# Dilated attention: softmax weights normalised before the transpose, and the value product formed channel-major in PSUM

A Trainium2 kernel in Tile, reviewed for correctness before it was run.

## The reference

~~~python
import jax, jax.numpy as jnp
from jax import lax
import numpy as np
D_MODEL = 2048
BATCH = 1
SEQ = 256
DEPTH = 2
MIX_WIDTH = D_MODEL
N_MIXERS = 4
GROUP_WIDTH = MIX_WIDTH // N_MIXERS
GMLP_CHUNK = 128
GMLP_GROUPS = 8
GMLP_GROUP_DIM = GROUP_WIDTH // GMLP_GROUPS
DIFF_HEAD_DIM = 64
DIFF_HEADS = GROUP_WIDTH // (2 * DIFF_HEAD_DIM)
ATTN_BLOCK = 128
DIL_HEAD_DIM = 64
DIL_HEADS = GROUP_WIDTH // DIL_HEAD_DIM
DIL_PATTERNS = ((128, 1), (512, 4), (2048, 16))
CONV_WIDTH = 31
CONV_CH = GROUP_WIDTH
D_FF = 4 * D_MODEL
N_IN_SPLITS = 10
IN_WIDTH = N_IN_SPLITS * GROUP_WIDTH
N_ALIBI_HEADS = DIFF_HEADS + DIL_HEADS
NORM_EPS = 1e-6
kernel_name = "hybrid_parallel_gmlp_diffattn_dilated_conformer"
def rmsnorm(x, g):
    xf = x.astype(jnp.float32)
    y = xf * lax.rsqrt(jnp.mean(xf * xf, axis=-1, keepdims=True) + NORM_EPS)
    return (y * g.astype(jnp.float32)).astype(x.dtype)
def layernorm_noparam(x):
    xf = x.astype(jnp.float32)
    mu = jnp.mean(xf, axis=-1, keepdims=True)
    xc = xf - mu
    y = xc * lax.rsqrt(jnp.mean(xc * xc, axis=-1, keepdims=True) + NORM_EPS)
    return y.astype(x.dtype)
def alibi_slopes():
    i = jnp.arange(1, N_ALIBI_HEADS + 1, dtype=jnp.float32)
    s = 2.0 ** (-8.0 * i / N_ALIBI_HEADS)
    diff_idx = np.arange(0, N_ALIBI_HEADS, 3)
    dil_idx = np.array([j for j in range(N_ALIBI_HEADS) if j % 3 != 0])
    return s[diff_idx], s[dil_idx]
def gmlp_mixer(u, v, w_s, b_s):
    B, S, _ = u.shape
    u = jax.nn.gelu(u)
    v = layernorm_noparam(jax.nn.gelu(v))
    nc = S // GMLP_CHUNK
    vc = v.reshape(B, nc, GMLP_CHUNK, GMLP_GROUPS, GMLP_GROUP_DIM)
    causal = jnp.tril(jnp.ones((GMLP_CHUNK, GMLP_CHUNK), dtype=bool))
    w = jnp.where(causal[None], w_s, jnp.zeros_like(w_s))
    z = jnp.einsum('gts,bcsgd->bctgd', w, vc) + b_s.T[None, None, :, :, None]
    return u * z.reshape(B, S, GROUP_WIDTH)
def diff_attention(q, k, v, lam, lam_init, subln_g, slopes):
    B, S = q.shape[:2]
    nb = S // ATTN_BLOCK
    scale = DIFF_HEAD_DIM ** -0.5
    key_pos = jnp.arange(S)
    qb = q.reshape(B, nb, ATTN_BLOCK, DIFF_HEADS, 2, DIFF_HEAD_DIM).transpose(1, 0, 2, 3, 4, 5)
    def block(args):
        qi, start = args
        s = jnp.einsum('bqhcd,bkhcd->bhcqk', qi, k).astype(jnp.float32) * scale
        dist = (start + jnp.arange(ATTN_BLOCK))[:, None] - key_pos[None, :]
        bias = -slopes[:, None, None, None] * dist.astype(jnp.float32)
        s = jnp.where(dist >= 0, s + bias, -jnp.inf)
        p = jax.nn.softmax(s, axis=-1)
        a = p[:, :, 0] - lam * p[:, :, 1]
        return jnp.einsum('bhqk,bkhe->bqhe', a.astype(v.dtype), v)
    o = lax.map(block, (qb, jnp.arange(nb) * ATTN_BLOCK))
    o = o.transpose(1, 0, 2, 3, 4).reshape(B, S, DIFF_HEADS, 2 * DIFF_HEAD_DIM)
    o = rmsnorm(o, subln_g) * (1.0 - lam_init)
    return o.reshape(B, S, GROUP_WIDTH)
def dilated_attention(q, k, v, slopes):
    B, S, H, dh = q.shape
    scale = dh ** -0.5
    results = []
    for window, dil in DIL_PATTERNS:
        n = window // dil
        seg = n * dil
        sp = -(-S // seg) * seg
        nb = sp // seg
        def to_classes(t):
            t = jnp.pad(t, ((0, 0), (0, sp - S), (0, 0), (0, 0)))
            t = t.reshape(B, sp // dil, dil, H, dh).transpose(0, 2, 3, 1, 4)
            return t.reshape(B, dil, H, nb, n, dh)
        def with_prev(t):
            prev = jnp.pad(t, ((0, 0), (0, 0), (0, 0), (1, 0), (0, 0), (0, 0)))[:, :, :, :-1]
            return jnp.concatenate([prev, t], axis=4)
        def from_classes(t):
            e = t.shape[-1]
            t = t.reshape(B, dil, H, sp // dil, e).transpose(0, 3, 1, 2, 4).reshape(B, sp, H, e)
            return t[:, :S]
        qc = to_classes(q)
        kb = with_prev(to_classes(k))
        vb = with_prev(to_classes(v))
        s = jnp.einsum('brhcqd,brhckd->brhcqk', qc, kb).astype(jnp.float32) * scale
        step = n + jnp.arange(n)[:, None] - jnp.arange(2 * n)[None, :]
        has_key = (jnp.arange(nb)[:, None, None] > 0) | (jnp.arange(2 * n)[None, None, :] >= n)
        valid = (step >= 0) & (step <= n) & has_key
        bias = -slopes[:, None, None, None] * (step * dil).astype(jnp.float32)
        s = jnp.where(valid, s + bias, -jnp.inf)
        m = jnp.max(s, axis=-1, keepdims=True)
        p = jnp.exp(s - m)
        l = jnp.sum(p, axis=-1, keepdims=True)
        o = jnp.einsum('brhcqk,brhckd->brhcqd', p.astype(v.dtype), vb).astype(jnp.float32)
        results.append((from_classes(m), from_classes(l), from_classes(o)))
    m_all = results[0][0]
    for m_i, _, _ in results[1:]:
        m_all = jnp.maximum(m_all, m_i)
    num = sum(jnp.exp(m_i - m_all) * o_i for m_i, _, o_i in results)
    den = sum(jnp.exp(m_i - m_all) * l_i for m_i, l_i, _ in results)
    return (num / den).astype(q.dtype).reshape(B, S, GROUP_WIDTH)
def conformer_conv(a, gate, w_dw, b_dw, norm_g):
    h = a * jax.nn.sigmoid(gate)
    h = lax.conv_general_dilated(
        h, w_dw[:, None, :].astype(h.dtype), window_strides=(1,), padding=[(CONV_WIDTH - 1, 0)],
        dimension_numbers=('NWC', 'WIO', 'NWC'), feature_group_count=CONV_CH)
    h = rmsnorm(h + b_dw, norm_g)
    return jax.nn.silu(h)
def setup_inputs(seed: int = 0) -> dict:
    key = jax.random.key(seed)
    ks = jax.random.split(key, 20)
    L, f32 = DEPTH, jnp.float32
    nrm = lambda k, shape, scale: jax.random.normal(k, shape, f32) * scale
    gain = lambda k, shape: 1.0 + 0.1 * jax.random.normal(k, shape, f32)
    return {
        "x": jax.random.normal(ks[0], (BATCH, SEQ, D_MODEL), f32),
        "g_mix_pre": gain(ks[1], (L, D_MODEL)),
        "g_mix_post": gain(ks[2], (L, D_MODEL)),
        "w_in": nrm(ks[3], (L, D_MODEL, IN_WIDTH), D_MODEL ** -0.5),
        "gmlp_w": nrm(ks[4], (L, GMLP_GROUPS, GMLP_CHUNK, GMLP_CHUNK), GMLP_CHUNK ** -0.5),
        "gmlp_b": gain(ks[5], (L, GMLP_GROUPS, GMLP_CHUNK)),
        "diff_lam": nrm(ks[6], (L, 4, DIFF_HEAD_DIM), 0.1),
        "diff_subln": gain(ks[7], (L, 2 * DIFF_HEAD_DIM)),
        "conv_w": nrm(ks[8], (L, CONV_WIDTH, CONV_CH), CONV_WIDTH ** -0.5),
        "conv_b": nrm(ks[9], (L, CONV_CH), 0.02),
        "conv_norm": gain(ks[10], (L, CONV_CH)),
        "w_out": nrm(ks[11], (L, MIX_WIDTH, D_MODEL), MIX_WIDTH ** -0.5),
        "g_ffn_pre": gain(ks[12], (L, D_MODEL)),
        "g_ffn_post": gain(ks[13], (L, D_MODEL)),
        "w_ff1": nrm(ks[14], (L, D_MODEL, D_FF), D_MODEL ** -0.5),
        "w_ff2": nrm(ks[15], (L, D_FF, D_MODEL), D_FF ** -0.5),
    }
def reference(x, g_mix_pre, g_mix_post, w_in, gmlp_w, gmlp_b, diff_lam, diff_subln,
              conv_w, conv_b, conv_norm, w_out, g_ffn_pre, g_ffn_post, w_ff1, w_ff2):
    B, S, _ = x.shape
    slopes_diff, slopes_dil = alibi_slopes()
    for li in range(DEPTH):
        h = rmsnorm(x, g_mix_pre[li])
        proj = jnp.einsum('bsd,de->bse', h, w_in[li])
        a_u, a_v, b_q, b_k, b_v, c_q, c_k, c_v, d_a, d_g = jnp.split(proj, N_IN_SPLITS, axis=-1)
        out_a = gmlp_mixer(a_u, a_v, gmlp_w[li], gmlp_b[li])
        lam_init = 0.8 - 0.6 * float(np.exp(-0.3 * li))
        lp = diff_lam[li].astype(jnp.float32)
        lam = jnp.exp(jnp.sum(lp[0] * lp[1])) - jnp.exp(jnp.sum(lp[2] * lp[3])) + lam_init
        out_b = diff_attention(
            b_q.reshape(B, S, DIFF_HEADS, 2, DIFF_HEAD_DIM),
            b_k.reshape(B, S, DIFF_HEADS, 2, DIFF_HEAD_DIM),
            b_v.reshape(B, S, DIFF_HEADS, 2 * DIFF_HEAD_DIM),
            lam, lam_init, diff_subln[li], slopes_diff)
        out_c = dilated_attention(
            c_q.reshape(B, S, DIL_HEADS, DIL_HEAD_DIM),
            c_k.reshape(B, S, DIL_HEADS, DIL_HEAD_DIM),
            c_v.reshape(B, S, DIL_HEADS, DIL_HEAD_DIM),
            slopes_dil)
        out_d = conformer_conv(d_a, d_g, conv_w[li], conv_b[li], conv_norm[li])
        mixed = jnp.concatenate([out_a, out_b, out_c, out_d], axis=-1)
        x = x + rmsnorm(jnp.einsum('bse,ed->bsd', mixed, w_out[li]), g_mix_post[li])
        h = rmsnorm(x, g_ffn_pre[li])
        f = jnp.square(jax.nn.relu(jnp.einsum('bsd,df->bsf', h, w_ff1[li])))
        x = x + rmsnorm(jnp.einsum('bsf,fd->bsd', f, w_ff2[li]), g_ffn_post[li])
    return x
_drawn_inputs = setup_inputs
def setup_inputs(seed=0):
    import zlib
    import numpy as np
    out = dict(_drawn_inputs(seed))
    spreads = {}
    factors = {'conv_b': 2.862}
    for name, (base, spread) in spreads.items():
        noise = np.random.default_rng([zlib.crc32(name.encode()), seed]).standard_normal(out[name].shape)
        drawn = base * np.exp(spread * noise) if base else spread * noise
        out[name] = __import__('jax').numpy.asarray(drawn.astype(out[name].dtype))
    for name, factor in factors.items():
        out[name] = (out[name] * factor).astype(out[name].dtype)
    return out
~~~

## The kernel before

This version passed the check below.

Parts that the change does not touch are left out, as marked.

~~~python
import math
from contextlib import ExitStack
import numpy as np
import concourse.bass as bass
import concourse.tile as tile
from concourse import mybir
from concourse.masks import make_identity
from concourse._compat import with_exitstack
F32 = mybir.dt.float32
F32R = mybir.dt.float32r
BF16 = mybir.dt.bfloat16
AF = mybir.ActivationFunctionType
ALU = mybir.AluOpType
AX = mybir.AxisListType
PSUM = bass.MemoryType.PSUM
P = 128
L = 2
D = 2048
T = 256
GW = 512
FF = 8192
KD = D // P
EPS = 1e-6
TAPS = 31
PAD = TAPS - 1
HALF = 8
N_HEADS_ALL = 12
MASKED = 3.0e38
W_BUFS, H_BUFS, X_BUFS = 3, 6, 2
LAG = 1.5
D_ = 0.13
EARLY = 0.13
HELD = 1
CALM_LAG = 1.0
TURNS = ((0, 0), (0, 1), (0, 2), (1, 0), (1, 1), (1, 2), (0, 3), (1, 3))
SLOPES = 2.0 ** (-8.0 * np.arange(1, N_HEADS_ALL + 1) / N_HEADS_ALL)
DIFF_SLOPES = [float(SLOPES[j]) for j in range(0, N_HEADS_ALL, 3)]
DIL_SLOPES = [float(SLOPES[j]) for j in range(N_HEADS_ALL) if j % 3 != 0]
SCALE = 64 ** -0.5
SLOPE_PAIRS = [(s, s) for s in DIFF_SLOPES] + [tuple(DIL_SLOPES[2 * i : 2 * i + 2]) for i in range(4)]
LAM_INIT = [0.8 - 0.6 * float(np.exp(-0.3 * li)) for li in range(L)]
A_U, A_V, B_Q, B_K, B_V, C_Q, C_K, C_V, D_A, D_G = range(10)
IN_ORDER = []
# ... lines 44 to 55 left out
OUT_GROUPS = (2, 1, 3, 0)
PG_MIX_PRE, PG_FFN_PRE = 0, 16
P_CONV_B, P_CONV_N, P_SUBLN, P_CONV_W = 32, 36, 40, 41
NPAR = P_CONV_W + 4 * TAPS
class Paced:
# ... lines 61 to 63 left out
    def __getattr__(self, name):
        f = getattr(self.engine, name)
        def call(*a, **k):
            start = max(self.t, self.lead.t) if self.lead else self.t
            for x in list(a) + list(k.values()):
                if hasattr(x, "tensor"):
                    start = max(start, self.known(x))
            if name == "activation" and a[2] not in (AF.Copy, AF.Square, self.table):
                start, self.table = start + 1.3, a[2]
            self.t = start + self.cost(name, a)
# ... lines 74 to 97 left out
def trunk_kernel(ctx, tc, xT, xt, wu, par, gpost, gw, gb, lam, ndist, mult, out):
    nc = tc.nc
    ctx.enter_context(tc.manual_schedule())
    const = ctx.enter_context(tc.tile_pool(name="const", bufs=1))
    big = ctx.enter_context(tc.tile_pool(name="big", bufs=1))
    wpool = ctx.enter_context(tc.tile_pool(name="wpool", bufs=W_BUFS))
    hpool = ctx.enter_context(tc.tile_pool(name="hpool", bufs=H_BUFS))
    ev = ctx.enter_context(tc.tile_pool(name="ev", bufs=2))
    st = ctx.enter_context(tc.tile_pool(name="st", bufs=1))
    tiny = ctx.enter_context(tc.tile_pool(name="tiny", bufs=2))
    pacc = ctx.enter_context(tc.tile_pool(name="pacc", bufs=4, space=PSUM))
    psc = ctx.enter_context(tc.tile_pool(name="psc", bufs=1, space=PSUM))
    ptr = ctx.enter_context(tc.tile_pool(name="ptr", bufs=1, space=PSUM))
    po = ctx.enter_context(tc.tile_pool(name="po", bufs=1, space=PSUM))
    tiny.tile([P, 8], F32, tag="even", name="even", bufs=1)
    Paced.written = {}
    G, PE = nc.gpsimd, Paced(nc.tensor, _pe_cost)
    V, S = Paced(nc.vector, _dve_cost, PE), Paced(nc.scalar, _act_cost, PE)
    Q = Paced(nc.sync, _dma_cost, V)
    prm = const.tile([P, L, NPAR], F32, name="prm")
    nc.scalar.dma_start(prm[:, 0, 0:KD], par[:, 0, 0:KD])
    X = big.tile([P, 2, D], F32, name="X")
    ones = const.tile([P, P], F32, name="ones")
    G.memset(ones, 1.0)
    warm = po.tile([P, P], F32, tag="o", name="warm")
    for _ in range(8):
        nc.tensor.matmul(warm, ones, ones, start=True, stop=True)
    epst = const.tile([P, 1], F32, name="epst")
    G.memset(epst, EPS)
    S.activation(tiny.tile([P, 1], F32, tag="pre", name="pre"), epst, AF.Copy)
    nc.gpsimd.dma_start(prm[:, 0, KD:], par[:, 0, KD:])
    nc.gpsimd.dma_start(prm[:, 1, :], par[:, 1, :])
    ndist_sb = const.tile([P, 3 * P], BF16, name="ndist_sb")
    mult_sb = const.tile([P, 3 * P], F32, name="mult_sb")
    ident = const.tile([P, P], F32, name="ident")
    make_identity(nc, ident)
    identb = const.tile([P, P], BF16, name="identb")
    G.tensor_copy(identb, ident)
    nsl = const.tile([P, 8, 2, 2], F32, name="nsl")
    qsc = const.tile([P, 8], F32, name="qsc")
    for pr in range(8):
        for j in range(2):
            s_ = SLOPE_PAIRS[pr][j]
            G.memset(nsl[:, pr, j, :], -s_)
            G.memset(qsc[64 * j : 64 * j + 64, pr : pr + 1], SCALE / s_)
    lamv = const.tile([P, L], F32, name="lamv")
    subg = const.tile([P, L], F32, name="subg")
    bt = const.tile([P, L, 8], F32, name="bt")
    def par_ap(li, c):
        return prm[:, li, c : c + 1]
    def prepare(room):
# ... lines 149 to 151 left out
        ndist_f = ev.tile([P, GW], F32, tag="junk", name="ndist_f", bufs=1)[:, 0 : 3 * P]
# ... lines 153 to 158 left out
        ls = tiny.tile([P, L, 2], F32, tag="ls", name="ls", bufs=1)
        V.reduce_sum(ls, lp, axis=AX.X)
        yield S, V.t + D_
        le = tiny.tile([P, L, 2], F32, tag="le", name="le", bufs=1)
        S.activation(le, ls, AF.Exp)
        yield V, S.t + D_
        for li in range(L):
            V.scalar_tensor_tensor(lamv[:, li : li + 1], le[:, li, 0:1], LAM_INIT[li], le[:, li, 1:2], ALU.add, ALU.subtract)
            V.tensor_scalar(subg[:, li : li + 1], par_ap(li, P_SUBLN), 1.0 - LAM_INIT[li], None, ALU.mult)
    n_units = wu.shape[0]
# ... lines 169 to 171 left out
    def load_one(parts=None):
        u = state["dma"]
        if u not in wt:
            wt[u] = wpool.tile([P, HALF * P], F32, tag="w", name=f"w{u}")
        c = slice(0, HALF * P) if parts is None else halves[parts]
        Q.dma_start(wt[u][:, c], wu[u][:, c])
        state["dma"] += parts != 0
    halves = [slice(j * HALF * P // 2, (j + 1) * HALF * P // 2) for j in range(2)]
    def split_part(j):
        u = state["hi"]
        if j == 0:
            wh[u], wl[u] = [hpool.tile([P, HALF * P], F32R, tag=x, name=f"{x}{u}") for x in "hl"]
            pool_of[u] = hpool
        c = halves[j]
        S.activation(wh[u][:, c], wt[u][:, c], AF.Copy)
        yield
        V.tensor_tensor(wl[u][:, c], wt[u][:, c], wh[u][:, c].bitcast(F32), ALU.subtract)
# ... lines 189 to 195 left out
    def split_hi():
        u = state["hi"]
        pool = room_for(u)
        h = pool.tile([P, HALF * P], F32R, tag="h", name=f"h{u}")
        l = pool.tile([P, HALF * P], F32R, tag="l", name=f"l{u}")
        pool_of[u] = pool
        S.activation(h, wt[u], AF.Copy)
        wh[u], wl[u], hi_at[u] = h, l, S.t
        state["hi"] += 1
# ... lines 205 to 211 left out
    def room_for(u):
        used = list(pool_of.values())
        if used.count(hpool) < H_BUFS:
            return hpool
# ... lines 216 to 235 left out
    def take(name):
        while name in locks:
            yield None, lambda: name not in locks
        locks.add(name)
        yield PE, freed.get(name, 0.0) + D_
    def give(name):
# ... lines 242 to 298 left out
    def later(f, n=1):
# ... lines 300 to 304 left out
        t = PE.t + 0.2
        soon.append(entry(g()))
    def idle():
        return not (soon or front or queue or back or any(ln is not None for ln in lanes))
    def mm_c(ps, u, k, rhs, kk, t=None, parts="hl"):
        w = slice(k * P, (k + 1) * P)
        if t is None and "h" in parts:
            PE.matmul(ps, wh[u][:, w], rhs[:, kk, :], start=kk == 0, stop=False)
# ... lines 313 to 323 left out
    def unit_c(rhs):
        force(lambda: held[0] < 4)
        ps = pacc.tile([P, 2 * T], F32, tag="acc", name=f"acc{unit[0]}")
# ... lines 327 to 338 left out
    def unit_t(xhl, have=None):
        force(lambda: held[0] < 3)
        pss = [pacc.tile([P, GW], F32, tag="acc", name=f"acct{unit[0]}_{t}") for t in range(2)]
        for e in range(8):
# ... lines 343 to 345 left out
            for k in range(2):
                if have is not None:
                    force(lambda: 2 * e + k in have)
                for t in range(2):
                    pump()
                    mm_t(pss[t], u, slice(k * GW, (k + 1) * GW), xhl, 2 * e + k, t)
            done(u)
        return pss
    def units_t(xhl, n, after):
# ... lines 355 to 357 left out
        for t in range(2):
            force(lambda: held[0] < 4)
            ps = pacc.tile([P, n], F32, tag="acc", name=f"accu{units[0]}_{t}")
            for kk in range(KD):
                u, k = units[kk // c], kk % c
                use(u)
                pump()
                mm_t(ps, u, slice(k * n, (k + 1) * n), xhl, kk, t)
                if t == 1 and k == c - 1:
                    done(u)
            later(lambda ps=ps, t=t: after(ps, t))
    def group_c(rhs, have, order, us):
        force(lambda: held[0] < 2 and "sc" not in locks)
        locks.add("sc")
        pss = [pacc.tile([P, 2 * T], F32, tag="acc", name=f"accg{unit[0]}_{j}") for j in range(3)]
        pss.insert(0, psc.tile([P, 2, GW], F32, tag="sc", name=f"accg{unit[0]}_3")[:, 0, :])
        u0 = unit[0]
        unit[0] += 8
        def summed(j):
            u = ev.tile([P, T], F32, tag="us", name="us", bufs=4)
            yield from evac(pss[j], u)
            us.append(u)
            if j == 0:
                give("sc")
# ... lines 382 to 402 left out
    def evac(ps, u):
        r = ev.tile([P, T], F32, tag="evr", name="evr", bufs=2)
        S.activation(r, ps[:, T:], AF.Copy)
        yield V, S.t + D_
        V.tensor_tensor(u, ps[:, 0:T], r, ALU.add)
        yield V, V.t
    def rsqrt(ss, n, shape, tag):
        a = tiny.tile(shape, F32, tag=tag + "a", name=tag + "a")
        V.tensor_scalar(a, ss, 1.0 / n, EPS, ALU.mult, ALU.add)
        yield S, V.t
        s = tiny.tile(shape, F32, tag=tag + "s", name=tag + "s")
        S.activation(s, ss, AF.Sqrt, bias=epst, scale=1.0 / n)
        yield V, S.t + D_
        r0 = tiny.tile(shape, F32, tag=tag + "r", name=tag + "r0")
# ... lines 417 to 422 left out
        r = tiny.tile(shape, F32, tag=tag, name=tag)
        V.scalar_tensor_tensor(r, a, 1.5, r0, ALU.add, ALU.mult)
        return r
    def spread(r, tag):
        yield S, V.t + D_
        dg = ev.tile([P, 2, P], F32, tag="dg", name="dg", bufs=1)
        for t in range(2):
            S.activation(dg[:, t, :], ident, AF.Copy, scale=r[:, t : t + 1])
        yield PE, S.t + D_
        yield from take("sc")
        ps = psc.tile([P, 2, GW], F32, tag="sc", name="spread")[:, 0, 0:T]
# ... lines 434 to 436 left out
        rb = st.tile([P, T], F32, tag=tag, name=tag)
        S.activation(rb, ps, AF.Copy)
        give("sc")
        return rb
    def hi_lo(dst, kk, src, scale=1.0):
        h = dst[:, kk, 0:T]
        S.activation(h, src, AF.Copy, scale=scale)
        yield V, S.t + D_
        if isinstance(scale, float):
            V.tensor_tensor(dst[:, kk, T:], src, h.bitcast(F32), ALU.subtract)
        else:
            V.scalar_tensor_tensor(dst[:, kk, T:], src, scale, h.bitcast(F32), ALU.mult, ALU.subtract)
    def x_square(t, q, sx):
        yield S, 0.0
        junk = ev.tile([P, GW], F32, tag="junk", name="junk", bufs=1)
        S.activation(junk, X[:, t, q * GW : (q + 1) * GW], AF.Square, accum_out=sx[:, t, q : q + 1])
    def x_stats(got, sx=None):
        if sx is None:
            ss = st.tile([P, T], F32, tag="ss", name="ssx")
            for k in range(KD):
                yield S, 0.0
                sq = ss if k == 0 else ev.tile([P, T], F32, tag="sq", name="sq")
                S.activation(sq, x_in[:, k, :], AF.Square)
                if k > 0:
                    yield V, S.t + D_
                    V.tensor_tensor(ss, ss, sq, ALU.add)
            yield PE, V.t + D_
            yield from take("o")
# ... lines 465 to 468 left out
        else:
            yield V, S.t + D_
            s2 = tiny.tile([P, 2], F32, tag="s2", name="s2")
# ... lines 472 to 475 left out
    def token_sums(ss):
        ps = po.tile([P, 2], F32, tag="o", name="sums")
# ... lines 478 to 480 left out
    def x_first(xhl, have):
        for k in range(4, KD):
            yield from hi_lo(xhl, k, x_in[:, k, :], par_ap(0, PG_MIX_PRE + k))
            have[0] = have[1] = (k + 1) // 4
            yield S, 0.0
    def y_rms(t, sy, beside):
        yield V, S.t + D_
        ss, a, s, r0, r = [tiny.tile([P, 1], F32, tag=f"y{j}", name=f"y{j}") for j in range(5)]
        V.reduce_sum(ss, sy[:, t, :], axis=AX.X)
        S.activation(s, ss, AF.Sqrt, bias=epst, scale=1.0 / D)
        V.tensor_scalar(a, ss, -0.5 / D, -0.5 * EPS, ALU.mult, ALU.add)
        beside()
        V.reciprocal(r0, s)
        V.scalar_tensor_tensor(a, a, r0, r0, ALU.mult, ALU.mult)
        V.scalar_tensor_tensor(r, a, 1.5, r0, ALU.add, ALU.mult)
        return r
    def turn(t, r, sx, xhl, li, gcol, have):
        yield None, lambda: True
        if t == 0:
            state["turned"] = 0
        for q in range(4):
            n = TURNS.index((t, q))
            place = sum(e[3] < n for e in front if len(e) > 3)
            front.insert(place, entry(turn_part(t, q, n, r, sx, xhl, li, gcol, have)) + [n])
    def turn_part(t, q, n, r, sx, xhl, li, gcol, have):
        c = slice(q * GW, (q + 1) * GW)
        yield V, 0.0
        V.scalar_tensor_tensor(X[:, t, c], yt[:, t, c], r, X[:, t, c], ALU.mult, ALU.add)
        yield PE, V.t + EARLY
        name, pool = (("tr", ptr), ("o", po))[n % 2]
        yield None, lambda: state["turned"] == n
        yield from take(name)
        state["turned"] += 1
        ps = pool.tile([P, 4, P], F32, tag=name, name="turned")
        for j in range(4):
            PE.transpose(ps[:, j, :], X[:, t, q * GW + j * P : q * GW + (j + 1) * P], ident)
        yield S, PE.t + D_
        for k in range(4 * q, 4 * q + 4):
            S.activation(xhl[:, k, t * P : (t + 1) * P], ps[:, k % 4, :], AF.Copy, scale=par_ap(li, gcol + k))
            yield (S, 0.0) if k % 4 < 3 else (V, S.t + D_)
        for k in range(4 * q, 4 * q + 4):
# ... lines 522 to 525 left out
        have[t] = q + 1
        front.append(entry(x_square(t, q, sx)))
    def finish(t, r):
        yield V, 0.0
        for n in range(4):
            c = slice(GW * n, GW * (n + 1))
            V.scalar_tensor_tensor(X[:, t, c], yt[:, t, c], r, X[:, t, c], ALU.mult, ALU.add)
            Q.dma_start(out[:, t, c], X[:, t, c])
    def y_block(ps, t, c, n, add, sy):
        y = yt[:, t, c]
        if add:
            yield V, 0.0
            V.tensor_tensor(y, ps, y, ALU.add)
            ps = y
            yield S, V.t + D_
        if sy is not None:
            junk = ev.tile([P, GW], F32, tag="junk", name="junk", bufs=1)
            S.activation(junk[:, 0 : c.stop - c.start], ps, AF.Square, accum_out=sy[:, t, n : n + 1])
            if n == 4:
                return ps
            yield V, 0.0
            V.tensor_tensor(y, ps, gpb[:, c], ALU.mult)
        elif not add:
            S.activation(y, ps, AF.Copy)
    def sublayer_end(rhs, first, add, li, gcol, n0=0):
        nonlocal xhl
        sy = tiny.tile([P, 2, 5], F32, tag="sy", name="sy", bufs=1)
        sx = tiny.tile([P, 2, 4], F32, tag="sx", name="sx", bufs=1)
        have, us = [0, 0], []
        pss = first
        for n in range(3):
            if pss is None:
                pss = unit_t(rhs)
            for t in range(2):
                later(lambda ps=pss[t], t=t, n=n: y_block(ps, t, slice(GW * n, GW * (n + 1)), n, add, sy))
            pss = None
        def last_in(ps, t, n):
            c = slice(T * (n + 3), T * (n + 4))
            y = yield from y_block(ps, t, c, n, add, sy)
            if n == 4:
                state["calm"] = state["held"] = state["end"] = li is not None
                r = yield from y_rms(t, sy, lambda: V.tensor_tensor(yt[:, t, c], y, gpb[:, c], ALU.mult))
                g = finish(t, r) if li is None else turn(t, r, sx, xhl, li, gcol, have)
                front.insert(0, entry(g))
        if li is not None:
            xhl = big.tile([P, KD, 2 * T], F32R, tag="xhl", name="xhl")
        units_t(rhs, T, lambda ps, t: last_in(ps, t, 3))
        sqrt_soon()
        units_t(rhs, T, lambda ps, t: last_in(ps, t, 4))
        if li is None:
            force(idle)
            return None, None
        state["calm"] = True
        group_c(xhl, have, ((0, 0), (1, 0), (2, 0), (0, 1), (1, 1), (2, 1), (3, None)), us)
        state["calm"] = state["end"] = False
        return us, sx
    def sqrt_soon():
        t = tiny.tile([P, 1], F32, tag="pre", name="pre")
        S.activation(t, epst, AF.Sqrt)
    def conv_in(a, g):
        yield S, V.t + D_
        S.activation(g, g, AF.Sigmoid)
        yield V, S.t + D_
        h = mx.tile([P, PAD + T], F32, tag="ch", name="ch", bufs=4)
        G.memset(h[:, 0:PAD], 0.0)
        V.tensor_tensor(h[:, PAD:], a, g, ALU.mult)
        return h
    def conv_gen(li, parts, mhl, ready):
        acc = mx.tile([P, 4, T], F32, tag="cacc", name="cacc", bufs=1)
        for pair in range(2):
            yield None, lambda: 2 * pair + 1 in parts
            for j in range(TAPS):
                for i in (2 * pair, 2 * pair + 1):
                    yield V, 0.0
                    w = par_ap(li, P_CONV_W + i * TAPS + j)
                    if j == 0:
                        V.tensor_scalar(acc[:, i, :], parts[i][:, 0:T], w, par_ap(li, P_CONV_B + i), ALU.mult, ALU.add)
                    else:
                        V.scalar_tensor_tensor(acc[:, i, :], parts[i][:, j : j + T], w, acc[:, i, :], ALU.mult, ALU.add)
        yield S, V.t + D_
        ss = st.tile([P, T], F32, tag="ss", name="css")
        S.activation(ss, acc[:, 0, :], AF.Square)
        for i in range(1, 4):
            sq = ev.tile([P, T], F32, tag="sq", name="sq")
            S.activation(sq, acc[:, i, :], AF.Square)
            yield V, S.t + D_
            V.tensor_tensor(ss, ss, sq, ALU.add)
            yield S, 0.0
        yield PE, V.t + D_
        yield from take("o")
        pt_ = token_sums(ss)
        yield V, PE.t + D_
        r = yield from rsqrt(pt_, GW, [P, 2], "rc")
        give("o")
        rb = yield from spread(r, "crb")
        yield V, S.t + D_
        for i in range(4):
            V.tensor_tensor(acc[:, i, :], acc[:, i, :], rb, ALU.mult)
            yield V, 0.0
        for i in range(4):
            S.activation(acc[:, i, :], acc[:, i, :], AF.Silu, scale=par_ap(li, P_CONV_N + i))
            yield S, 0.0
        for i in range(4):
            yield from hi_lo(mhl, 8 + i, acc[:, i, :])
            ready.add(8 + i)
            yield S, 0.0
    COL = (slice(0, P), slice(P, 3 * P))
    def scores(pr, q, k, s2, nm):
        yield PE, V.t + D_
        yield from take("sc")
        ps = psc.tile([P, 2, GW], F32, tag="sc", name="sc")
        for j in range(2):
            PE.matmul(ps[:, j, 0 : 3 * P], identb, ndist_sb, start=True, stop=False)
        for b in range(2):
            for j in range(2):
                r = slice(64 * j, 64 * j + 64)
                PE.matmul(ps[:, j, COL[b]], q[r, b * P : (b + 1) * P], k[r, 0 : (b + 1) * P], start=False, stop=b == 1)
        scored.append(1)
        yield V, PE.t + D_
        m = tiny.tile([P, 2, 2], F32, tag=nm + "m", name="m", bufs=1)
        V.reduce_max(m[:, :, 0], ps[:, :, 0:P], axis=AX.X)
        yield V, 0.0
        V.reduce_max(m[:, :, 1], ps[:, :, P : 3 * P], axis=AX.X)
        yield V, V.t
        V.tensor_tensor(m, m, nsl[:, pr], ALU.mult)
        yield S, V.t + D_
        l = tiny.tile([P, 2, 2], F32, tag=nm + "l", name="l", bufs=1)
        for j in range(2):
            for b in range(2):
                S.activation(s2[:, j, COL[b]], ps[:, j, COL[b]], AF.Exp, bias=m[:, j, b : b + 1], scale=SLOPE_PAIRS[pr][j], accum_out=l[:, j, b : b + 1])
            yield S, 0.0
        give("sc")
        yield V, S.t + D_
        return l
    def transposed(p, nm):
        yield from take("tr")
        ps = ptr.tile([P, 3, P], F32, tag="tr", name="tr")
        for b in range(3):
            PE.transpose(ps[:, b, :], p[:, b * P : (b + 1) * P], ident)
        yield S, PE.t + D_
        pt = mx.tile([P, 3, P], F32, tag=nm + "pt", name="pt", bufs=1)
        S.activation(pt, ps, AF.Copy)
        give("tr")
        yield PE, S.t + D_
        return pt
    def values(o, c0, pt, v, w):
        PE.matmul(o[:, 0, c0], pt[:, 0, :], v[:, 0, w], start=True, stop=True)
        PE.matmul(o[:, 1, c0], pt[:, 1, :], v[:, 0, w], start=True, stop=False)
        PE.matmul(o[:, 1, c0], pt[:, 2, :], v[:, 1, w], start=False, stop=True)
    def turned(on, mhl, kk, scale, ready):
        yield PE, S.t + D_
        yield from take("tr")
        ps = ptr.tile([P, T], F32, tag="tr", name="trd")
        for b in range(2):
            PE.transpose(ps[:, b * P : (b + 1) * P], on[:, b, :], ident)
        yield S, PE.t + D_
        yield from hi_lo(mhl, kk, ps, scale)
        give("tr")
        ready.add(kk)
    def dil_gen(lane, li, pr, q, k, v, mhl, ready):
        nm = f"n{lane}"
        p = mx.tile([P, 2, 3 * P], F32, tag=nm + "s2", name="p2", bufs=1)
        yield from scores(4 + pr, q, k, p, nm)
        l = tiny.tile([P, 2, 2], F32, tag=nm + "l2", name="l2", bufs=1)
        for j in range(2):
            for b in range(2):
                V.scalar_tensor_tensor(p[:, j, COL[b]], p[:, j, COL[b]], 1.0, mult_sb[:, COL[b]], ALU.mult, ALU.mult, accum_out=l[:, j, b : b + 1])
                yield V, 0.0
        V.reciprocal(l, l)
        yield PE, V.t + D_
        pt = yield from transposed(p[:, 0], nm)
        yield from take("o")
        o = po.tile([P, 2, P], F32, tag="o", name="od")
        values(o, slice(0, 64), pt, v, slice(128 * pr, 128 * pr + 64))
        pt = yield from transposed(p[:, 1], nm)
        values(o, slice(64, 128), pt, v, slice(128 * pr + 64, 128 * pr + 128))
        yield S, PE.t + D_
        on = mx.tile([P, 2, P], F32, tag=nm + "on", name="on", bufs=1)
        for b in range(2):
            for j in range(2):
                S.activation(on[:, b, 64 * j : 64 * j + 64], o[:, b, 64 * j : 64 * j + 64], AF.Copy, scale=l[:, j, b : b + 1])
        give("o")
        yield from turned(on, mhl, pr, 1.0, ready)
    def diff_gen(lane, li, h, q, k, v, mhl, ready):
        nm = f"n{lane}"
        p = mx.tile([P, 2, 3 * P], F32, tag=nm + "s2", name="p2", bufs=1)
        l = yield from scores(h, q, k, p, nm)
        V.reciprocal(l, l)
        yield V, V.t
        V.tensor_scalar(l[:, 1], l[:, 1], lamv[:, li : li + 1], None, ALU.mult)
        yield S, V.t + D_
        for b in range(2):
            S.activation(p[:, 1, COL[b]], p[:, 1, COL[b]], AF.Copy, scale=l[:, 1, b : b + 1])
        for b in range(2):
            yield V, S.t + D_ if b == 0 else 0.0
            V.scalar_tensor_tensor(p[:, 0, COL[b]], p[:, 0, COL[b]], l[:, 0, b : b + 1], p[:, 1, COL[b]], ALU.mult, ALU.subtract)
        yield PE, V.t + D_
        pt = yield from transposed(p[:, 0], nm)
        yield from take("o")
        o = po.tile([P, 2, P], F32, tag="o", name="ob")
        values(o, slice(0, P), pt, v, slice(h * P, (h + 1) * P))
        yield S, PE.t + D_
        ss = tiny.tile([P, 2], F32, tag=nm + "oss", name="oss", bufs=1)
        on = mx.tile([P, 2, P], F32, tag=nm + "on", name="onb", bufs=1)
        for b in range(2):
            S.activation(on[:, b, :], o[:, b, :], AF.Square, accum_out=ss[:, b : b + 1])
        yield V, S.t + D_
        rs = yield from rsqrt(ss, P, [P, 2], nm + "ors")
        yield S, V.t + D_
        for b in range(2):
            S.activation(on[:, b, :], o[:, b, :], AF.Copy, scale=rs[:, b : b + 1])
        give("o")
        yield from turned(on, mhl, 4 + h, subg[:, li : li + 1], ready)
    def gate_gen(lane, li, vn, wT, done_z):
        for c in range(2):
            yield V, S.t + D_
            s6 = tiny.tile([P, 6], F32, tag="s6", name="s6")
            V.bn_stats(s6, vn[:, c, :])
            yield V, V.t
            mv = tiny.tile([P, 2], F32, tag="mv", name="mv")
            V.bn_aggr(mv, s6)
            yield V, V.t
            rs = yield from rsqrt(mv[:, 1:2], 1, [P, 1], "vrs")
            yield V, V.t
            V.tensor_scalar(vn[:, c, :], vn[:, c, :], mv[:, 0:1], rs, ALU.subtract, ALU.mult)
            yield PE, V.t + D_
            yield from take("o")
            z = po.tile([P, 8, 64], F32, tag="o", name="z")
            for g in range(8):
                PE.matmul(z[:, g, :], wT[:, g, :], vn[:, c, 64 * g : 64 * g + 64], start=True, stop=True)
            yield V, PE.t + D_
            V.tensor_tensor(vn[:, c, :].rearrange("p (g d) -> p g d", g=8), z, bt[:, li, :].unsqueeze(2).to_broadcast([P, 8, 64]), ALU.add)
            give("o")
            done_z.append(c)
    def gate_out(lane, u, z, done_z, mhl, ready):
        for c in range(2):
            yield None, lambda: c in done_z
            yield V, V.t
            V.tensor_tensor(u[:, c, :], u[:, c, :], z[:, c, :], ALU.mult)
            yield PE, V.t + D_
            yield from take("tr")
            ps = ptr.tile([P, 4, P], F32, tag="tr", name="tra")
            for j in range(4):
                PE.transpose(ps[:, j, :], u[:, c, j * P : (j + 1) * P], ident)
            yield S, PE.t + D_
            h, l = mhl[:, 12:16, c * P : (c + 1) * P], mhl[:, 12:16, T + c * P : T + (c + 1) * P]
            S.activation(h, ps, AF.Copy)
            yield V, S.t + D_
            V.tensor_tensor(l, ps, h.bitcast(F32), ALU.subtract)
            give("tr")
        ready.update(range(12, 16))
    def mtile(tag, bufs):
        return mx.tile([P, T], F32, tag=tag, name=tag, bufs=bufs)
    x_in = big.tile([P, KD, T], F32, tag="mhl", name="x_in")
    def load_x(a, b):
        Q.dma_start(x_in[:, a:b, :], xT[:, a:b, :])
    load_x(0, 2)
    load_one(0)
    load_x(2, 4)
    load_one(1)
    load_one(0)
    load_one(1)
    load_x(4, 8)
    load_one()
    for li in range(L):
        rx = []
        if li == 0:
            us = []
            sx = None
            xhl = big.tile([P, KD, 2 * T], F32R, tag="xhl", name="xhl")
            have = [0, 0]
            g = x_first(xhl, have)
            for u in range(2):
                for j in range(2):
                    parts = [split_part(j)]
                    if u == 0:
                        parts = [hi_lo(xhl, 2 * j + k, x_in[:, 2 * j + k, :], par_ap(0, PG_MIX_PRE + 2 * j + k)) for k in range(2)] + parts
                    for _ in range(2):
                        for p in parts:
                            next(p, None)
                if u == 0:
                    load_x(8, 12)
            have[0] = have[1] = 1
            for u in range(2, 4):
                for _ in range(4):
                    next(g)
                use(u)
                if u == 2:
                    load_x(12, 16)
            front.append(entry(g))
            state["calm"] = True
            group_c(xhl, have, [(q, None) for q in range(4)], us)
            state["calm"] = False
            front.append(entry(x_stats(rx)))
        else:
            front.append(entry(x_stats(rx, sx)))
        if li > 0:
            state["extra"] = None
            ffn.close()
        mix = ExitStack()
        mx = mix.enter_context(tc.tile_pool(name=f"mx{li}", bufs=2, reuse_waits="tile"))
        parts, chans, vtok, scored, started, ready, done_z = {}, {}, {}, [], 0, set(), []
        if li == 0:
            room = mx.tile([P, 4 * T], F32, tag="cacc", name="room", bufs=1)
            back.append(entry(prepare(room)))
        def chan_in(grp, i, c, ps=None):
            if ps is not None:
# ... lines 833 to 836 left out
            if grp in (B_Q, C_Q):
                pr = i + (4 if grp == C_Q else 0)
                V.scalar_tensor_tensor(c, c, qsc[:, pr : pr + 1], rx[0], ALU.mult, ALU.mult)
            else:
                V.tensor_tensor(c, c, rx[0], ALU.mult)
# ... lines 842 to 844 left out
            elif grp == C_K:
                queue.append(lambda lane: dil_gen(lane, li, i, chans[C_Q, i], c, vtok[C_V], mhl, ready))
            elif grp == B_K:
                queue.append(lambda lane: diff_gen(lane, li, i, chans[B_Q, i], c, vtok[B_V], mhl, ready))
        def tok_in(grp, pss, vs):
            for t in range(2):
                yield S, 0.0
                S.activation(vs[:, t, :], pss[t], AF.Gelu_apprx_tanh if grp in (A_V, A_U) else AF.Copy, scale=rx[1][:, t : t + 1])
            if grp == A_V:
                queue.append(lambda lane: gate_gen(lane, li, vs, wT, done_z))
            elif grp == A_U:
                queue.append(lambda lane: gate_out(lane, vs, vtok[A_V], done_z, mhl, ready))
        for n, (kind, grp, i) in enumerate(IN_ORDER[4:]):
            if kind == "t":
                pss = unit_t(xhl)
                if n == 0:
                    force(lambda: rx)
                    mhl = big.tile([P, KD, 2 * T], F32R, tag="mhl", name=f"mhl{li}")
                    back.append(entry(conv_gen(li, parts, mhl, ready)))
                    if li == 0:
                        for t in range(2):
                            Q.dma_start(X[:, t, :], xt[:, t, :])
                if grp == A_U:
                    force(lambda: set(range(4)) <= ready)
                vtok[grp] = vs = mx.tile([P, 2, GW], F32, tag="g4", name="vt", bufs=4)
                later(lambda grp=grp, pss=pss, vs=vs: tok_in(grp, pss, vs), 2)
                if grp == B_V:
                    wT = mx.tile([P, 8, P], F32, tag="g4", name="wT", bufs=4)
# ... lines 873 to 883 left out
            later(lambda grp=grp, i=i, ps=ps: chan_in(grp, i, None, ps))
        pss = unit_t(mhl, ready)
        force(lambda: idle())
        mix.close()
        ffn = ExitStack()
        fp = ffn.enter_context(tc.tile_pool(name=f"fp{li}", bufs=1, reuse_waits="tile"))
        state["extra"] = ffn.enter_context(tc.tile_pool(name=f"hx{li}", bufs=X_BUFS, reuse_waits="tile"))
        state["extra_to"] = (li + 1) * (n_units // L) + 8
        def utile():
            return fp.tile([P, T], F32, tag="u", name="u", bufs=4)
        def gain(i):
            g = fp.tile([P, D], F32, tag="gpb", name="gpb")
            G.dma_start(g, gpost[i, li].partition_broadcast(P))
            return g
        yt = fp.tile([P, 2, D], F32, tag="yt", name="yt")
        gpb = gain(0)
        us, sx = sublayer_end(mhl, pss, False, li, PG_FFN_PRE)
        rx = []
        front.append(entry(x_stats(rx, sx)))
        yt = fp.tile([P, 2, D], F32, tag="yt", name="yt")
        gpb = gain(1)
        for blk in range(4):
            fhl = big.tile([P, KD, 2 * T], F32R, tag="mhl", name=f"f{li}_{blk}")
            ready = set()
            def f_in(u, j, ps=None, fhl=fhl, ready=ready):
                if ps is not None:
                    u = utile()
# ... lines 911 to 916 left out
                yield S, V.t + D_
                yield from hi_lo(fhl, j, u)
                ready.add(j)
            j = 0
            if blk == 0:
# ... lines 922 to 929 left out
            while j < KD:
                ps = unit_c(xhl)
                later(lambda ps=ps, j=j: f_in(None, j, ps))
                j += 1
            pss = unit_t(fhl, ready)
            if blk == 3:
                args = (None, None) if li == L - 1 else (li + 1, PG_MIX_PRE)
                us, sx = sublayer_end(fhl, pss, True, *args)
                continue
            for n in range(4):
                if n > 0:
                    pss = unit_t(fhl)
                for t in range(2):
                    later(lambda ps=pss[t], t=t, n=n, blk=blk: y_block(ps, t, slice(GW * n, GW * (n + 1)), n, blk > 0, None))
    ffn.close()
def _pack_weights(w_in, w_out, w_ff1, w_ff2):
# ... lines 946 to 957 left out
    for li in range(L):
# ... lines 959 to 961 left out
        for kind, grp, i in IN_ORDER:
            if kind == "c":
                b = blocked(w[:, grp * GW + i * P : grp * GW + (i + 1) * P])[0]
            else:
                b = tokens(w[:, grp * GW : (grp + 1) * GW])
            (first if len(first) < 4 else rest).append(b)
        parts.append(grouped(np.stack(first)))
        parts += rest
        wo = np.concatenate([w_out[li][g * GW : (g + 1) * GW] for g in OUT_GROUPS])
        parts += ending(wo)
        f1 = blocked(w_ff1[li])
        for blk in range(4):
            b = f1[blk * KD : (blk + 1) * KD]
            if blk == 0:
                parts.append(grouped(b[:4]))
                b = b[4:]
            parts.append(b.reshape(-1, P, 1024))
            b = w_ff2[li][blk * D : (blk + 1) * D]
            parts += ending(b) if blk == 3 else [tokens(b[:, n * GW : (n + 1) * GW]) for n in range(4)]
# ... lines 981 to 988 left out
def kernel(x, g_mix_pre, g_mix_post, w_in, gmlp_w, gmlp_b, diff_lam, diff_subln,
# ... lines 990 to 1013 left out
    args = [nc.dram_tensor(n, a.shape, mybir.dt.from_np(a.dtype), kind="ExternalInput").ap() for n, a in arrays.items()]
    args.append(nc.dram_tensor("out_0", (P, 2, D), F32, kind="ExternalOutput").ap())
# ... lines 1016 to 1021 left out
~~~

## The change

The dilated-attention generator is meant to produce its output already in the channel-by-token layout that the output projection reads. The probabilities are scaled by the reciprocal row sums while the queries still lie on partitions, then both heads are transposed. The values then serve as the stationary operand, so each head lands on its own 64 partitions of one PSUM tile. This drops the separate output copies and the final two transposes, and the key-block-0 product covers both query blocks in one 256-column matmul.

~~~diff
--- before.py
+++ after.py
@@ -656,15 +656,15 @@
             yield S, 0.0
         give("sc")
         yield V, S.t + D_
         return l
-    def transposed(p, nm):
+    def transposed(p, nm, j=0):
         yield from take("tr")
         ps = ptr.tile([P, 3, P], F32, tag="tr", name="tr")
         for b in range(3):
             PE.transpose(ps[:, b, :], p[:, b * P : (b + 1) * P], ident)
         yield S, PE.t + D_
-        pt = mx.tile([P, 3, P], F32, tag=nm + "pt", name="pt", bufs=1)
+        pt = mx.tile([P, 3, P], F32, tag=f"{nm}pt{j}", name="pt", bufs=1)
         S.activation(pt, ps, AF.Copy)
         give("tr")
         yield PE, S.t + D_
         return pt
@@ -691,22 +691,26 @@
             for b in range(2):
                 V.scalar_tensor_tensor(p[:, j, COL[b]], p[:, j, COL[b]], 1.0, mult_sb[:, COL[b]], ALU.mult, ALU.mult, accum_out=l[:, j, b : b + 1])
                 yield V, 0.0
         V.reciprocal(l, l)
-        yield PE, V.t + D_
-        pt = yield from transposed(p[:, 0], nm)
+        yield S, V.t + D_
+        for j in range(2):
+            for b in range(2):
+                S.activation(p[:, j, COL[b]], p[:, j, COL[b]], AF.Copy, scale=l[:, j, b : b + 1])
+        yield PE, S.t + D_
+        pts = []
+        for j in range(2):
+            pts.append((yield from transposed(p[:, j], nm, j)))
         yield from take("o")
-        o = po.tile([P, 2, P], F32, tag="o", name="od")
-        values(o, slice(0, 64), pt, v, slice(128 * pr, 128 * pr + 64))
-        pt = yield from transposed(p[:, 1], nm)
-        values(o, slice(64, 128), pt, v, slice(128 * pr + 64, 128 * pr + 128))
-        yield S, PE.t + D_
-        on = mx.tile([P, 2, P], F32, tag=nm + "on", name="on", bufs=1)
+        o = po.tile([P, T], F32, tag="o", name="od")
         for b in range(2):
             for j in range(2):
-                S.activation(on[:, b, 64 * j : 64 * j + 64], o[:, b, 64 * j : 64 * j + 64], AF.Copy, scale=l[:, j, b : b + 1])
+                w = slice(128 * pr + 64 * j, 128 * pr + 64 * j + 64)
+                PE.matmul(o[64 * j : 64 * j + 64, b * P : T], v[:, b, w], pts[j][:, b : 2] if b == 0 else pts[j][:, 2], start=b == 0, stop=b == 1)
+        yield S, PE.t + D_
+        yield from hi_lo(mhl, pr, o)
         give("o")
-        yield from turned(on, mhl, pr, 1.0, ready)
+        ready.add(pr)
     def diff_gen(lane, li, h, q, k, v, mhl, ready):
         nm = f"n{lane}"
         p = mx.tile([P, 2, 3 * P], F32, tag=nm + "s2", name="p2", bufs=1)
         l = yield from scores(h, q, k, p, nm)
~~~

## The check

The check is the build for the chip, then a run in the instruction-level simulator with its race detector on. The run must end, and the outputs must be finite and agree with the reference within bounds. The ways it can end:

A. it passes
B. a data race: two accesses to the same memory (SBUF, PSUM or DRAM) that nothing orders, a PSUM bank conflict among them
C. a semaphore race: a wait that different increments can meet, or an increment or clear that is not ordered with a wait and can change what the wait sees
D. deadlock or hang: instructions wait on each other for ever, whether the build finds the cycle, the simulator stops, or the run times out
E. NaN or inf turns up in an output or on the way
F. wrong values: finite, but they differ from the reference by more than the check allows
G. a read of memory that was never written or still holds another tile's data, or an access out of bounds
H. the build refuses the kernel: no space, an operand or instruction that the hardware rules do not allow, or a check of the builder such as low-precision accumulation
I. the chip stops the program with an error

## The review, before the run

**PSUM accumulation in `o` (risky by kind).** The issue order is b=0 j=0, b=0 j=1, b=1 j=0, b=1 j=1, so two groups are open in one bank together.
- The j=0 start writes partitions 0–63 (quadrants 0 and 1). The j=1 start writes partitions 64–127 (quadrants 2 and 3).
- The Trainium skill's PSUM page says a start clears bits over the bank times only the quadrants written, so the second start leaves head 0's bits set.
- The b=1 matmul then adds onto columns 128:256, which b=0 filled through `pts[j][:, b : 2]`. Columns 0:128 hold only key block 0, as causality requires.
- Columns 0:128 never see `stop=True`. The unchanged `scores` has the same shape, since its columns 0:128 close only through the b=1 matmul.

**Layout.** `pt[:, 0]` is query block 0 with key block 0, `pt[:, 1]` is query block 1 with key block 0, and `pt[:, 2]` is query block 1 with key block 1.
- With lhsT `v[:, b, w]` (128 keys by 64 channels), the output is channel 64j+d by token. `turned` used to deliver exactly this to `mhl[:, pr]`.
- `w` starts at 128·pr + 64·j, the same slices as before.

**Matmul legality.**
- Output starts at partitions 0 and 64 with M=64, which are legal column tiles. Both use all 128 rows, so no two row tiles write one bank.
- N is 256 or 128, within a bank. Operands are plain F32.
- The 256-column case pairs a two-dimensional output with a `[P, 2, P]` moving operand. Element counts agree (256) and the operand is contiguous. No visible line shows the same pairing, so a strict shape check would refuse it.

**Normalisation.** `V.reciprocal(l, l)` precedes the four Copy activations. `l[:, j, b]` is per query row and `COL[b]` selects that query block's columns, so the scaling is right. Row scaling commutes with the value product, and precision stays fp32. Copy needs no table switch.

**SBUF slots.** Both transposed heads are now live together, and the tags `pt0` and `pt1` keep them apart with `bufs=1` each. One shared tag would have blocked. `diff_gen` uses the default `j=0`. A lane runs one generator at a time, so the next `pt0` write follows the old readers.

**Locks and order.** `transposed` takes and gives `tr` twice, and `o` is taken only afterwards. The old code held `o` while asking for `tr`, so nesting has decreased. `hi_lo(mhl, pr, o)` emits the ScalarE read and then the VectorE read before `give("o")`. Tile orders the next PE write behind both. VectorE has a single PSUM input here.

**Readiness.** `ready.add(pr)` follows the last emitted read of `v`. The wait `force(lambda: set(range(4)) <= ready)` before the fifth `g4` tile therefore still protects the value tile.

**Space (least trusted).** `pt1` adds 1536 bytes per partition per lane. The `on` tag is not saved, because `diff_gen` keeps it.
- Permanent pools: big 81,920; hpool 49,152; wpool 12,288; ev about 11,264; const, st and tiny about 10.6 KB. The total is about 165 KB of roughly 213 KB usable.
- That leaves about 47 KB for `mx`. With two lanes, the visible `mx` tags came to 36,352 bytes before and 39,424 now.
- About 8 KB remains for the `mtile` buffers, whose counts are in omitted lines. Seven 1 KB buffers would fit; eight or more, or a third lane, could overflow. This cannot be closed from the lines shown.

**Uninitialised reads.** Every column of `p`, `pts` and `o` that is read has been written. The division is the same reciprocal as before.

Chances: A 64%, B 2%, C 1%, D 4%, E 1%, F 7%, G 2%, H 18%, I 1%.

Forecast: A

## The result

The version passed the check. It also gave the right result on a Trainium2 chip.

## Which parts matter

Each of these was run through the same check:

- the change without its part at lines 666 to 666 (from `pt = mx.tile([P, 3, P], F32, tag=nm + "pt", name="pt", bufs=1)`) of the kernel before: deadlocked ("DeadlockException: Deadlock detected! / Tile pt_1195 (needed by I-1196, InstActivation from kernel.py::78) is waiting for a slot of tag 'n0pt' of pool 'mx0' (bufs=1); all of that tag's slots are held by pt_1171. / Tile w39_1252 (needed by I-1253, InstDMACopy from kernel.py::78) is waiting for a slot of tag 'w' of pool 'wpool' (bufs=3); all of that tag's slots are held by w36_1097, w37_1144, w38_1163.")
- the change without its part at lines 695 to 708 (from `yield PE, V.t + D_`) of the kernel before: passed the check

## Why

The version passed the check and gave the right result on the chip. Two runs with a part left out bear on the explanation.

**The two transposed heads.** The old body read each `pt` through `values(...)` before it made the next one. The new loop makes both first: `pts.append((yield from transposed(p[:, j], nm, j)))`. Both tiles are then live until the matmuls, so each head has its own tag, `tag=f"{nm}pt{j}"`.

The run that kept `nm + "pt"` deadlocked. The tool says `pt_1195` is waiting for the one slot of `n0pt`, and that `pt_1171` holds it. In code order:
- the holder is head 0's `pt`, written by the ScalarE copy of trip j=0;
- the waiter is head 1's `pt`, written by the copy of trip j=1;
- only then come the matmuls, in the order b=0 j=0, b=0 j=1, b=1 j=0, b=1 j=1.

Head 0's slot comes free only after b=1 j=0. That matmul stands on PE behind b=0 j=1, which reads the tile that has no slot, and so the cycle closes. If a lane runs one generator at a time, as the review says (that code is in lines left out), only a pair inside one `dil_gen` fits, because any other holder has its readers emitted before the next `pt`. The second complaint, about `w39_1252`, looks like a consequence: the weight splits also use ScalarE. The message does not prove this.

The run without lines 695–708 passed. There the old body uses the new `transposed` with its default `j=0`, so both heads share a tag again. That is safe, because `values` has emitted head 0's reads before the second `transposed` starts. The separate tag is therefore needed by the collected `pts` alone.

**Accumulation in `o`.** Both heads write one bank, and the second start comes while the first group is still open. What keeps head 0's sum is `o[64 * j : 64 * j + 64, b * P : T]`: head 0 lies in quadrants 0–1 and head 1 in 2–3. The Trainium skill's PSUM page says a start clears the written bits only in the quadrants it writes. The b=1 matmul covers columns 128:256, already written by b=0, and adds there. `start=True` at b=1 would have overwritten key block 0's share for query block 1 (not run).

**Layout.** With b=0, `pts[j][:, b : 2]` is both query blocks against key block 0. `pts[j][:, 2]` is query block 1 against key block 1. The product with `v[:, b, w]` is channel 64j+d by token, which is what `turned` used to write to `mhl[:, pr]`. The pass shows that the builder takes a two-dimensional output with a `[P, 2, P]` moving operand.

**Normalisation.** `V.reciprocal(l, l)` comes before the four copies with `scale=l[:, j, b : b + 1]`. These act while queries are on partitions, so one scale per partition is right. Scaling after the transpose with the same operand would have scaled by key (not run).

**Reuse of `o`.** In `hi_lo`, ScalarE reads `o` into `h`. VectorE then reads `o` together with `h`, so it follows the first read. `give("o")` comes after both are emitted.

**Space.** The build accepted the extra 1536 bytes per partition per lane. How much room was left is not shown. Whether the new form is faster is not shown either.

## On a chip

The simulator follows the written bits of PSUM, but that the chip keeps head 0's bits when head 1 starts in other quadrants of the same bank rests on the Trainium skill's PSUM page. The chip run reported above agrees with it: the result was right. Nothing shown says how many chip runs were made.

## The review in hindsight

The forecast was right. The step that a run bears out directly was the slot count: "Both transposed heads are now live together, and the tags `pt0` and `pt1` keep them apart". Its remark that "One shared tag would have blocked" is what the run with the old tag showed. The review stated that without working out the cycle through the order of the matmuls on PE, which would have made it firm.

The quadrant argument for the two open groups also agrees with the pass. The doubts over the operand shape and the space are settled by the build.

One step rested on something not printed: the review calls the `A_U` tile "the fifth `g4` tile", but the order of the units in `IN_ORDER` is in lines left out. The wait that it quotes is in the code, and `ready.add(pr)` still comes after the reads of `v`, so the conclusion rests on that order.

## What to carry to other kernels

When a change collects tiles that used to be consumed one by one, count how many of one tag are live before the first is released, and compare with `bufs`. Follow the release to the last reader in engine order: here it stood behind a reader of the waiting tile. When two accumulation groups are open in one PSUM bank, check that their outputs lie in different 32-partition quadrants; if they share quadrants, one way that keeps the written bits right is that only the first matmul issued there uses a start, that it writes every quadrant the others write, and that the groups use disjoint columns.
